# A change to a kernel

A Trainium2 kernel in raw Bass. Each change is traced through the code before it is run; then its result is given, and at the end why.

## The inputs

From the reference program:

~~~python
D_MODEL = 1024
BATCH = 1
SEQ = 4096
DEPTH = 1
DEC_BATCH = 1
DEC_SEQ = 32
PAST_LEN = 4096
CHUNK = 64
D_MIX = D_MODEL
D_A = D_MIX // 2
D_B = D_MIX - D_A
CONV_A = 3
CONV_B = 31
RMS_EPS = 1e-6
LN_EPS = 1e-5
D_IN = 4 * D_A + 3 * D_B
SPLITS = [D_A, 2 * D_A, 3 * D_A, 4 * D_A, 4 * D_A + D_B, 4 * D_A + 2 * D_B]
kernel_name = "hybrid_shortconv_conformerconv_stream_step"
_drawn_inputs = setup_inputs
def setup_inputs(seed: int = 0) -> dict:
    key = jax.random.key(seed)
    ks = jax.random.split(key, 14)
    f32 = jnp.float32
    return {
        "x_prompt": jax.random.normal(ks[0], (BATCH, SEQ, D_MODEL), f32),
        "x_sample": jax.random.normal(ks[1], (DEC_BATCH, DEC_SEQ, D_MODEL), f32),
        "state_conv_a": jax.random.normal(ks[2], (DEPTH, DEC_BATCH, CONV_A - 1, D_A), f32),
        "state_conv_b": 0.5 * jax.random.normal(ks[3], (DEPTH, DEC_BATCH, CONV_B - 1, D_B), f32),
        "norm_g": 1.0 + 0.02 * jax.random.normal(ks[4], (DEPTH, D_MODEL), f32),
        "w_in": jax.random.normal(ks[5], (DEPTH, D_MODEL, D_IN), f32) * D_MODEL ** -0.5,
        "conv_a_w": jax.random.normal(ks[6], (DEPTH, CONV_A, D_A), f32) * CONV_A ** -0.5,
        "conv_b_w": jax.random.normal(ks[7], (DEPTH, CONV_B, D_B), f32) * CONV_B ** -0.5,
        "conv_b_bias": 0.02 * jax.random.normal(ks[8], (DEPTH, D_B), f32),
        "ln_b_g": 1.0 + 0.02 * jax.random.normal(ks[9], (DEPTH, D_B), f32),
        "ln_b_b": 0.02 * jax.random.normal(ks[10], (DEPTH, D_B), f32),
        "w_out": jax.random.normal(ks[11], (DEPTH, D_MIX, D_MODEL), f32) * D_MIX ** -0.5,
        "final_norm_g": 1.0 + 0.02 * jax.random.normal(ks[12], (D_MODEL,), f32),
    }
def setup_inputs(seed=0):
    import zlib
    import numpy as np
    out = dict(_drawn_inputs(seed))
    spreads = {}
    factors = {'conv_b_bias': 6.37, 'ln_b_g': 8.0, 'ln_b_b': 8.0, 'final_norm_g': 2.888}
    for name, (base, spread) in spreads.items():
        noise = np.random.default_rng([zlib.crc32(name.encode()), seed]).standard_normal(out[name].shape)
        drawn = base * np.exp(spread * noise) if base else spread * noise
        out[name] = __import__('jax').numpy.asarray(drawn.astype(out[name].dtype))
    for name, factor in factors.items():
        out[name] = (out[name] * factor).astype(out[name].dtype)
    return out
~~~

## The kernel

This version passes the check below. Parts that the changes do not touch are left out, as marked.

~~~python
import concourse.bass as bass
from concourse import mybir
from contextlib import ExitStack
F32 = mybir.dt.float32
F32R = mybir.dt.float32r
I32 = mybir.dt.int32
ALU = mybir.AluOpType
ACT = mybir.ActivationFunctionType
P = 128
D = 1024
KC = D // P
DA = 512
JT = DA // P
SEQ, SAMPLE = 4096, 32
KA, KB = 3, 31
HA, HB = KA - 1, KB - 1
RMS_EPS, LN_EPS = 1e-6, 1e-5
RMS_SCALE = D ** -0.5
BLOCKS = 9
TB = 460
PAD = BLOCKS * TB - SEQ - SAMPLE
S0, P0 = PAD, PAD + SAMPLE
TOK = BLOCKS * TB
STAT_COLS = 4
STAT_ROWS = TB // STAT_COLS
HALF = KC // 2
HC = HALF * P
SECTION = {"h": 0, "b": 1, "c": 2, "z": 3, "a": 4, "g": 5, "zb": 6}
ORDER = [("ga", 0), ("zz", 0), ("hc", 0), ("ga", 1), ("bz", 0), ("hc", 1), ("bz", 1),
         ("ga", 2), ("zz", 1), ("hc", 2), ("ga", 3), ("bz", 2), ("hc", 3), ("bz", 3)]
G14 = len(ORDER)
UNITS = 5
PERIODS = UNITS * G14
II, III = G14, 4 * G14
PRODUCTS = 7 * (III - II)
# ... lines 36 to 72 left out
def numbered(ops):
    at, c = {}, 0
# ... lines 75 to 92 left out
VW, UW = 968, 928
VP, UP = HB + SAMPLE + HB, HA + SAMPLE + HA
BLK0 = TB - P0
# ... lines 96 to 108 left out
    before, after, end = {}, {}, {}
    for n in range(PERIODS):
        quota = tap_quota(n)
        before[n], after[n] = [], []
# ... lines 113 to 125 left out
OB = 512
# ... lines 127 to 132 left out
FIRST_BANK = [7, 6]
HI_ORDER = [0, 1, 3, 2, 4, 5, 6]
def build_program(nc, A):
    ctx = ExitStack()
    with ctx:
        def sb(name, shape, dt=F32, scope=ctx):
            return scope.enter_context(nc.sbuf_tensor(name, shape, dt))
# ... lines 140 to 143 left out
        def sem(name):
            return ctx.enter_context(nc.semaphore(name))
        conv_d = nc.dram_tensor("conv_spill", [DA, TOK], F32).ap()
# ... lines 147 to 149 left out
        forms_d = nc.dram_tensor("weight_forms", [G14, P, 8 * 2 * HC], F32).ap()
        ident = sb("ident", [P, P])
        mean_w, mean_w_f32 = sb_two("mean_w", [P, P])
        gain = sb("gain", [P, KC])
        wb = sb("conv_b_taps", [P, JT, KB])
        bias_b = sb("conv_b_bias_sb", [P, JT])
        wa = sb("conv_a_taps", [P, JT, KA])
        hist_b = sb("hist_b", [P, JT, HB])
        hist_a = sb("hist_a", [P, JT, HA])
        v_carry = sb("v_carry", [P, JT, HB])
        u_carry = sb("u_carry", [P, JT, HA])
        ln_g = sb("ln_g", [P, JT])
# ... lines 162 to 167 stand in the diff
        ssq = sb("row_mean_sq", [P, 2])
        mean_sq = sb("row_mean_sq_eps", [P, 2])
        rstd = sb("rstd", [P, 2])
        early = ExitStack()
        v = sb("v", [P, 2, VW], F32, early)
        acc = sb("conv_b_out", [P, 944], F32, early)
        sets = sb("sets", [P, 2, 4, TB], F32, early)
        ca = sb("conv_a_acc", [P, 2 * TB], F32, early)
# ... lines 176 to 178 left out
        xf, xf_f32 = sb_two("xf", [P, 7, 2 * HALF, TB], early)
        st = sb("x_raw", [P, 4, HALF, TB], F32, early)
        ring, ring_f32 = sb_two("w_ring", [P, 9, 2, HC], early)
# ... lines 182 to 192 left out
        cb1 = sb("conv_b_1", [P, JT, OB])
        hrow = sb("h_rows", [P, 2, D])
        raw = sb("x_rows_again", [P, 2, D])
        cb = [cb0, cb1]
        MIX = [mix1, mix2]
        MIX_F32 = [mix1_f32, mix2_f32]
        ps = ctx.enter_context(nc.psum_tensor("ps", [P, 8, 512], F32))
# ... lines 200 to 207 stand in the diff
            flat = xf_flat_f32 if f32 else xf_flat
            return flat[:, 2 * HC * a:2 * HC * b].rearrange("p (c l m) -> p c l m", c=b - a, l=2)
        def raw_weights(g, f):
            if g == 1:
                return ring_f32[:, 8, :, :] if f == 0 else row[:, :].rearrange("p (c m) -> p c m", c=2)
            at = (8 + f) * 2 * HC
            return xf_flat_f32[:, at:at + 2 * HC].rearrange("p (c m) -> p c m", c=2)
# ... lines 215 to 229 left out
        def out_pair(s):
            return ps[:, 2 * s:2 * s + 2, :].rearrange("p b t -> p (b t)")
        def slot_of(q):
            return (q + 4) % 9
# ... lines 234 to 249 stand in the diff
        x01_lo = sem("x01_lo")
        st_in = [sem(f"x_raw_in_{x}") for x in range(4)]
        rows_in = sem("x_row_in")
        row_sq = sem("x_row_squared")
        x_ms = sem("x_mean_square_eps")
# ... lines 255 to 261 left out
        xf_lo = sem("x_form_lo")
        x8_hi = sem("x8_hi")
        x8_lo = sem("x8_lo")
        w_in = [[sem(f"w_raw_in_{f}_{s}") for s in range(2)] for f in range(2)]
        w_sum = sem("w_sums")
        w_hi = sem("w_hi")
        w_lo_w = sem("w_lo_of_weights")
        w_lo_s = sem("w_lo_of_sums")
        forms_out = [[sem(f"w_forms_out_{h}_{s}") for s in range(2)] for h in range(2)]
        ring_in = [sem(f"w_ring_in_{s}") for s in range(9)]
        tile_done = sem("tile_done")
        product_done = sem("product_done")
        half_done = sem("half_tile_done")
# ... lines 275 to 432 left out
        def _(sp):
            chan = lambda t: t.rearrange("(j p) k -> p j k", p=P)
            consts = [(wb[:, :, :], chan(A["conv_b_w"])), (wa[:, :, :], chan(A["conv_a_w"])),
# ... lines 436 to 448 stand in the diff
            def load_row(w, r):
# ... lines 450 to 452 left out
                need(sp, row_sq, 8 * (w - 1) + r)
                src = prompt_rows(2 * w + r // STAT_COLS)[:, r % STAT_COLS, :]
                sp.dma_start(row[0:STAT_ROWS, :], src).then_inc(rows_in, 16)
            def load_st(w, x):
                if w == 1:
                    sp.wait_ge(x01_lo, 8)
                else:
                    sp.wait_ge(xf_lo, 7 * (w - 1))
                src = A["xT"][2 * w + x // 2, :, x % 2].rearrange("p (k t) -> p k t", t=TB)
                sp.dma_start(st[:, x, :, :], src).then_inc(st_in[x], 16)
            def send_rstd(w, b):
                sp.wait_ge(x_rstd, stat_count(w, b) + 2)
                at = P * STAT_COLS * (2 * w + b)
                dst = rstd_d[0, at:at + TB].rearrange("(r c) -> r c", c=STAT_COLS)
                sp.dma_start(dst, x_rs[0:STAT_ROWS, STAT_COLS * b:STAT_COLS * (b + 1)]).then_inc(rstd_out, 16)
            def spread_rstd(w, b):
                sp.wait_ge(rstd_out, 16 * stat_count(w, b))
                need(sp, x_scaled, 8 * (stat_count(w, b) - 1))
                at = P * STAT_COLS * (2 * w + b)
# ... lines 472 to 487 left out
            def load_w(g):
# ... lines 489 to 492 left out
                for f in range(2):
                    src = A["w_in"][weight_tiles(g)[f]].rearrange("p (c m) -> p c m", c=2)
                    sp.dma_start(raw_weights(g, f), src).then_inc(w_in[f][g % 2], 16)
            def store_forms(g):
                dst = forms_d[g].rearrange("p (c l m) -> p c l m", c=8, l=2)
                sp.wait_ge(w_lo_w, 2 * g + 2)
                sp.dma_start(dst[:, 0:4], chunks(g, 0, 4).bitcast(F32)).then_inc(forms_out[0][g % 2], 16)
                sp.wait_ge(w_lo_s, 2 * g + 2)
                sp.dma_start(dst[:, 4:8], chunks(g, 4, 8).bitcast(F32)).then_inc(forms_out[1][g % 2], 16)
            def load_ring(g, c, slot):
                src = forms_d[g].rearrange("p (c l m) -> p c l m", c=8, l=2)
                sp.dma_start(ring[:, slot, :, :].bitcast(F32), src[:, c]).then_inc(ring_in[slot], 16)
            def load_form(q):
                g, i = q // 7 % G14, q % 7
                if q == 0:
                    for h in range(2):
                        for s in range(2):
                            sp.wait_ge(forms_out[h][s], 16 * 7)
                if 5 <= q < 9:
                    sp.wait_ge(tile_done, 4 * II)
                if q >= 9:
# ... lines 514 to 523 stand in the diff
                blocks = 1 if uu == 4 else 2
                cols = slice(2 * TB * uu, 2 * TB * uu + blocks * TB)
                if kind(n) == "bz":
                    sp.wait_ge(dve_made, DVE_AT[n, "z"])
                    sp.dma_start(outa_d[P * q:P * (q + 1), cols].rearrange("p (b t) -> p b t", t=TB),
                                 sets[:, s, QA:QA + blocks, :]).then_inc(spill_ab[s], 16)
                if kind(n) == "zz":
                    sp.wait_ge(act_made, ACT_AT[n, "A" if uu == 4 else "B"])
                    sp.dma_start(zb_d[2 * P * q:2 * P * q + P, cols].rearrange("p (b t) -> p b t", t=TB),
                                 sets[:, s, QA:QA + blocks, :]).then_inc(spill_ab[s], 16)
                    sp.wait_ge(act_made, ACT_AT[n, "D" if uu == 4 else "C"])
                    sp.dma_start(zb_d[2 * P * q + P:2 * P * (q + 1), cols].rearrange("p (b t) -> p b t", t=TB),
                                 sets[:, s, QD:QD + blocks, :]).then_inc(spill_dc[s], 16)
                if uu in (0, 4) and kind(n) in ("ga", "hc"):
                    stream = "sample" if uu == 0 else "prompt"
                    rows = slice(P * q, P * (q + 1))
                    if kind(n) == "ga":
                        job, at = JT * uu + q, SAMPLE if uu == 0 else TB
# ... lines 542 to 544 left out
                    else:
                        at = SAMPLE if uu == 0 else TB
                        sp.wait_ge(dve_made, DVE_AT[n, "u1s" if uu == 0 else "u1"])
                        sp.dma_start(A[f"new_a_{stream}"][rows, :], u[:, at:at + HA]).then_inc(u_state, 16)
            def store_conv(job):
# ... lines 550 to 555 left out
                else:
                    at = 2 * TB * uu
# ... lines 558 to 562 left out
            def load_wo(e):
                if e == 0:
                    sp.wait_ge(product_done, PRODUCTS)
                need(sp, wo_hi, e - 1)
                sp.dma_start(wo_f32[:, e, 1, :], A["w_out"][P * e:P * (e + 1), :]).then_inc(wo_in[e % 2], 16)
            def load_first(dst, dram, L, j, arrived):
                src = dram[P * j:P * (j + 1), ln_cols(L):ln_cols(L) + OB]
                sp.dma_start(dst[:, j, :], src).then_inc(arrived, 16)
            def first_loads(g, half):
# ... lines 572 to 577 left out
                if g == 4 and half == 0:
                    for s in range(2):
                        sp.wait_ge(spill_ab[s], ab_sent(2 * G14 + s))
                        sp.wait_ge(spill_dc[s], dc_sent(2 * G14 + s))
                if g in (4, 5):
# ... lines 583 to 588 stand in the diff
                sp.wait_ge(ln, ln_event(L - 2, LN_OPS))
                w = ln_width(L)
                src = conv_d.rearrange("(j p) t -> p j t", p=P)[:, :, bass.ds(ln_cols(L), w)]
                sp.dma_start(cb[s][:, :, 0:w], src).then_inc(cb_in[s], 16)
            def load_mix(L, s):
                if not isinstance(L, int) or L >= 2:
                    sp.wait_ge(out_done, RT * (L - 1))
                w = ln_width(L)
# ... lines 597 to 611 stand in the diff
            load_w(2)
            for dst, src in consts:
                sp.dma_start(dst, src).then_inc(const_in, 16)
# ... lines 615 to 628 left out
            for n in range(II, III):
                if n == II:
                    for q in range(5, 9):
                        load_form(q)
                for i in range(7):
                    if i == 0:
                        prepare_x(n, True)
                    if i == 1:
                        store_convs(n)
# ... lines 638 to 647 stand in the diff
                    load_wo(g)
                for c in range(4):
                    if c == 1:
# ... lines 651 to 658 stand in the diff
                if isinstance(R, int) and R == SAMPLE_ROWS:
                    return A[f"{name}_sample"]
                return A[f"{name}_prompt"][bass.ds(P * R, P), :]
            def load_residual(R, s, rows):
                need(sp, h_done, R - 1)
                src = rows_of(R, "x")
                sp.dma_start(raw[0:rows, s, :], src).then_inc(res_in[s], 16)
            def store_y(R, s, rows):
                sp.wait_ge(y_done, R + 1)
                sp.dma_start(rows_of(R, "y"), hrow[0:rows, s, :]).then_inc(y_out[s], 16)
# ... lines 669 to 678 left out
            sp.wait_ge(half_done, 4 * G14)
# ... lines 680 to 682 left out
            sp.dma_start(fgain[:, :], A["final_norm_g"].to_broadcast([P, D])).then_inc(fg_in, 16)
# ... lines 684 to 692 left out
            run_steps(sp, step)
            sp.wait_ge(y_out[0], 16 * (SEQ // P // 2 + 1))
# ... lines 695 to 705 stand in the diff
                pool.wait_ge(h_sumsq, count)
                pool.tensor_tensor(mean_sq[0:rows, r:r + 1], ssq[0:rows, r:r + 1], eps[0:rows, :],
                                   ALU.add).then_inc(h_ms, 1)
                pool.wait_ge(h_ms, count)
                pool.tensor_tensor(rstd[0:rows, r:r + 1], mean_sq[0:rows, r:r + 1],
# ... lines 711 to 723 stand in the diff
                part = st[:, e // HALF, e % HALF, :]
                pool.tensor_tensor(part, part, spread[:, 0:TB], ALU.mult).then_inc(x_scaled, 1)
            def prepare_x(n):
                w, g = unit(n) + 1, n % G14
                if w > 4:
# ... lines 729 to 735 stand in the diff
                    for x in range(e, e + 4):
                        x_scale(w, x)
# ... lines 738 to 744 stand in the diff
                w11, w12, w21, w22 = [raw_chunk(g, c) for c in range(4)]
                pool.tensor_tensor(low(4), w21, w22, ALU.add).then_inc(w_sum, 1)
# ... lines 747 to 749 left out
                pool.wait_ge(w_sum, 4 * g + 3)
                pool.tensor_tensor(low(7), w12, low(5), ALU.subtract).then_inc(w_sum, 1)
            def sums_low(g):
                pool.wait_ge(w_sum, 4 * g + 4)
                for h in range(2):
                    pool.wait_ge(w_hi, 4 * g + 3 + h)
                    pool.tensor_tensor(chunks(g, 4 + 2 * h, 6 + 2 * h)[:, :, 1, :],
                                       chunks(g, 4 + 2 * h, 6 + 2 * h, True)[:, :, 1, :],
                                       chunks(g, 4 + 2 * h, 6 + 2 * h)[:, :, 0, :].bitcast(F32),
                                       ALU.subtract).then_inc(w_lo_s, 1)
            def edges(n):
                uu, q = unit(n), which(n)
                job = JT * uu + q
                if kind(n) == "ga":
                    wait_v_free(pool, job)
                    to = v[:, job % 2, 0:HB]
                    if uu == 0:
                        pool.wait_ge(const_in, 112)
                        pool.tensor_copy(to, hist_b[:, q, :]).then_inc(pool_made, 1)
                        pool.memset(v[:, job % 2, HB + SAMPLE:VP], 0.0).then_inc(pool_made, 1)
                    else:
                        pool.wait_ge(pool_made, POOL_AT[n - G14, "carry"])
                        pool.tensor_copy(to, v_carry[:, q, :]).then_inc(pool_made, 1)
                if kind(n) == "hc":
                    wait_u_free(pool, n)
                    if uu == 0:
                        pool.tensor_copy(u[:, 0:HA], hist_a[:, q, :]).then_inc(pool_made, 1)
                        pool.memset(u[:, HA + SAMPLE:UP], 0.0).then_inc(pool_made, 1)
# ... lines 778 to 797 left out
            def carry(n):
# ... lines 799 to 802 left out
                if kind(n) == "ga":
                    at = VW - HB if uu == 0 else 2 * TB
                    pool.tensor_copy(v_carry[:, q, :], v[:, q % 2, at:at + HB]).then_inc(pool_made, 1)
                else:
                    at = UP + BLK0 + TB - HA if uu == 0 else 2 * TB
# ... lines 808 to 814 left out
            def sums(L, s):
# ... lines 816 to 819 left out
                pool.tensor_tensor(ta[:, :, 0:w], cb[s][:, 0:2, 0:w], cb[s][:, 2:4, 0:w],
                                   ALU.add).then_inc(ln_sum, 1)
                pool.wait_ge(ln_sum, 2 * L + 1)
                pool.tensor_tensor(ta[:, 0, 0:w], ta[:, 0, 0:w], ta[:, 1, 0:w], ALU.add).then_inc(ln_sum, 1)
# ... lines 824 to 832 left out
                                   MIX[s][:, 1, 0:JT, 0:w].bitcast(F32), ALU.subtract).then_inc(a_lo, 1)
            def out_weight_low(e):
# ... lines 835 to 846 stand in the diff
                edges(n - 1)
# ... lines 848 to 852 left out
            for n in range(II, III):
# ... lines 854 to 876 left out
            def step(L, s):
                for r, (R, rs, rows) in enumerate(row_tiles(L)):
                    row_rstd(rs, rows, R + 1)
# ... lines 880 to 883 left out
                        sum_low(L + 2)
# ... lines 885 to 895 stand in the diff
                act.activation(row[0:STAT_ROWS, :], row[0:STAT_ROWS, :], ACT.Square, scale=RMS_SCALE,
                               accum_out=x_sq_sum[0:STAT_ROWS, r:r + 1]).then_inc(row_sq, 1)
            def times_gain(w, e):
                x = e // HALF
                k = e % KC
                act.wait_ge(st_in[x], 16 * (w + 1))
                part = st[:, x, e % HALF, :]
                act.activation(part, part, ACT.Copy, scale=gain[:, k:k + 1]).then_inc(x_gain, 1)
# ... lines 904 to 912 left out
            def weight_high(g, p):
                if p < 2:
                    wait_chunks_free(act, g)
                    act.wait_ge(w_in[p][g % 2], 16 * (g // 2 + 1))
                    of = raw_weights(g, p)
                else:
                    act.wait_ge(w_sum, 4 * g + 2 * p - 2)
                    of = chunks(g, 2 * p, 2 * p + 2, True)[:, :, 1, :]
# ... lines 921 to 928 stand in the diff
                x_slot_free(act, w, i)
                src = {P1: (x_scaled, 16 * (w - 1) + 4, 0), P2: (x_scaled, 16 * (w - 1) + 8, 1),
                       P3: (x_scaled, 16 * w, 3), P5: (xf_sum, 4 * w - 3, None), P7: (xf_sum, 4 * w - 2, 2),
                       P6: (xf_sum, 4 * w - 1, 0), P4: (xf_sum, 4 * w, 1)}[i]
                act.wait_ge(src[0], src[1])
                for h in range(2):
                    k = slice(2 * h, 2 * h + 2)
                    of = xf_f32[:, i, HALF + 2 * h:HALF + 2 * h + 2, :] if src[2] is None else st[:, src[2], k, :]
                    act.activation(xf[:, i, k, :], of, ACT.Copy).then_inc(xf_hi, 1)
            def x8_high(r):
                act.wait_ge(x_scaled, 48 + 4 * (r // 2) + 4)
                act.wait_ge(product_done, product(III - 1, P1))
                act.activation(xf[:, 0, 2 * r:2 * r + 2, :], st[:, r // 2, 2 * (r % 2):2 * (r % 2) + 2, :],
                               ACT.Copy).then_inc(x8_hi, 1)
            FUNC = {"ga": ACT.Sigmoid, "zz": ACT.Silu, "hc": ACT.Copy, "bz": ACT.Silu}
            def evacuate(n, t):
                if t % 2 and kind(n) != "zz":
                    return
                wait_tile(act, n, t)
                (wait_a_free, wait_d_free, wait_b_free, wait_c_free)[t](act, n)
                act.activation(sets[:, n % 2, QUARTER[TILE_QUARTER[t]], :], ps[:, bank_of(n, t), 0:TB],
                               FUNC[kind(n)]).then_inc(act_made, 1)
            def copy(n, i, quarter, copied):
                bank = set_banks(n)[0 if i == P5 else 2]
                act.wait_ge(product_done, product(n, i))
                act.activation(sets[:, n % 2, quarter, :], ps[:, bank, 0:TB], ACT.Copy).then_inc(copied, 1)
            def gate_in_place(n):
# ... lines 956 to 958 left out
                for x, name in enumerate(act_ops(n)):
# ... lines 960 to 963 left out
                    else:
                        act.wait_ge(c22_made, n - II + 1)
                        src = ps[:, set_banks(n)[2], 0:TB] if name == "D" else q
                        if name == "D":
                            act.wait_ge(product_done, product(n, P4))
                        act.activation(q, src, FUNC[kind(n)]).then_inc(act_made, 1)
            def out_weight_high(e):
                act.wait_ge(wo_in[e % 2], 16 * (e // 2 + 1))
                act.activation(wo[:, e, 0, :], wo_f32[:, e, 1, :], ACT.Copy).then_inc(wo_hi, 1)
# ... lines 973 to 978 stand in the diff
                w = ln_width(L)
                act.wait_ge(ln, ln_event(L, 1))
                act.activation(tb[:, :, 0:w], cb[s][:, 0:2, 0:w], ACT.Square).then_inc(ln_sq, 1)
                act.wait_ge(ln_mean, L + 1)
                act.activation(ta[:, :, 0:w], cb[s][:, 2:4, 0:w], ACT.Square).then_inc(ln_sq, 1)
            def sum_high(L):
                w = ln_width(L)
                act.wait_ge(ln_sum, 2 * L + 2)
                act.activation(ta_split[:, 1, 0:w], ta[:, 0, 0:w], ACT.Copy).then_inc(ln_sum_hi, 1)
            def var_high(L):
                w = ln_width(L)
                act.wait_ge(ln, ln_event(L, 3))
                act.activation(tb_split[:, 1, 0:w], tb[:, 0, 0:w], ACT.Copy).then_inc(ln_var_hi, 1)
            def silus(L, s):
                w = ln_width(L)
                act.wait_ge(ln, ln_event(L, 16))
                for j in range(JT):
                    act.activation(cb[s][:, j, 0:w], cb[s][:, j, 0:w], ACT.Silu, scale=ln_g[:, j:j + 1],
                                   bias=ln_b[:, j:j + 1]).then_inc(ln_silu, 1)
            def mixed_b_high(L, s):
# ... lines 999 to 1020 stand in the diff
            weight_high(1, 3)
            evacuate(0, 2)
            for n in range(1, II):
                last_unit = n == II - 1
                if n == 1:
                    evacuate(n, 0)
                    evacuate(n, 1)
# ... lines 1028 to 1100 left out
            def row_square_out(R, s, rows):
                act.wait_ge(h_done, R + 1)
                act.activation(out_pair(2)[0:rows, :], hrow[0:rows, s, :], ACT.Square, scale=RMS_SCALE,
                               accum_out=ssq[0:rows, s:s + 1]).then_inc(h_sumsq, 1)
# ... lines 1105 to 1112 left out
                    if more(L, 2) and r == 1:
                        sum_high(L + 2)
# ... lines 1115 to 1120 stand in the diff
                for k in range(KC):
                    if k % HALF == 0:
                        dve.wait_ge(st_in[2 * b + k // HALF], 16)
                    part = st[:, 2 * b + k // HALF, k % HALF, :]
                    dve.scalar_tensor_tensor(part, part, gain[:, k:k + 1], ps[:, FIRST_BANK[b], 0:TB],
                                             ALU.mult, ALU.mult).then_inc(x01_scaled, 1)
            def first_x_low(b):
                for r in range(4):
                    dve.wait_ge(x01_hi, 4 * b + r + 1)
                    dve.tensor_tensor(standing_x(b, 1, 2 * r, 2 * r + 2),
                                      st[:, 2 * b + r // 2, 2 * (r % 2):2 * (r % 2) + 2, :],
                                      standing_x(b, 0, 2 * r, 2 * r + 2).bitcast(F32),
                                      ALU.subtract).then_inc(x01_lo, 1)
            def weights_low(g):
                for f in range(2):
                    dve.wait_ge(w_hi, 4 * g + f + 1)
                    dve.tensor_tensor(chunks(g, 2 * f, 2 * f + 2)[:, :, 1, :], raw_weights(g, f),
                                      chunks(g, 2 * f, 2 * f + 2)[:, :, 0, :].bitcast(F32),
                                      ALU.subtract).then_inc(w_lo_w, 1)
            def form_sum(w, step):
                if step == 0:
                    x_slot_free(dve, w, P5)
                    dve.wait_ge(x_scaled, 16 * w)
                    dve.tensor_tensor(xf_f32[:, P5, HALF:, :], st[:, 2, :, :], st[:, 0, :, :],
# ... lines 1145 to 1150 left out
                elif step == 2:
                    dve.wait_ge(xf_lo, 7 * (w - 1) + P1 + 1)
                    dve.tensor_tensor(st[:, 0, :, :], st[:, 2, :, :], st[:, 0, :, :], ALU.add).then_inc(xf_sum, 1)
# ... lines 1154 to 1157 left out
            def form_low(w, i):
                dve.wait_ge(xf_hi, 14 * (w - 1) + 2 * HI_ORDER.index(i) + 2)
                src = {P1: 0, P2: 1, P3: 3, P7: 2, P6: 0, P4: 1}.get(i)
                of = xf_f32[:, P5, HALF:, :] if i == P5 else st[:, src, :, :]
# ... lines 1162 to 1192 left out
                first_tile_made(n, "A")
# ... lines 1194 to 1318 left out
            def b_low(L, s):
                w = ln_width(L)
                dve.wait_ge(b_hi, L + 1)
# ... lines 1322 to 1334 stand in the diff
                taps(TAPS_BEFORE[n])
                if n + 1 < II:
                    weights_low(n + 1)
# ... lines 1338 to 1430 left out
        def _(pe):
            def split_product(out, terms, start=True, stop=True, goes_on=False):
                mm = None
                for x, (ahi, alo, bhi, blo) in enumerate(terms):
                    pe.matmul(out, ahi, bhi, start=(start and x == 0), stop=False, skip_group_check=goes_on)
                    pe.matmul(out, ahi, blo, start=False, stop=False, skip_group_check=goes_on)
# ... lines 1437 to 1442 stand in the diff
                for c in range(STAT_COLS):
                    col = STAT_COLS * b + c
                    mm = pe.matmul(to[:, c, :], x_rs[0:STAT_ROWS, col:col + 1].to_broadcast([STAT_ROWS, P]),
                                   ident[0:STAT_ROWS, 0:STAT_ROWS], start=True, stop=True)
                mm.then_inc(first_spread, 1)
            def weight_cols(chunk, k):
                cols = slice(P * k, P * (k + 1))
                return chunk[:, 0, cols], chunk[:, 1, cols]
            def standing_tile(n, t):
# ... lines 1452 to 1456 left out
                for r in range(4):
                    if n == 0 and f == 0:
                        pe.wait_ge(x01_lo, 4 * b + r + 1)
# ... lines 1460 to 1463 left out
                    mm = split_product(ps[:, bank_of(n, t), 0:TB], terms, r == 0, r == 3)
# ... lines 1465 to 1500 left out
            def late_tile(n, t):
# ... lines 1502 to 1510 left out
                elif g == 2:
                    wait_evacuated(pe, III - 1, 1)
                else:
                    wait_evacuated(pe, n - 3, t)
                for h in range(2):
# ... lines 1516 to 1518 left out
                    pe.wait_ge(ring_in[late_slot(r)], late_weights_in(r))
                    terms = [(*weight_cols(ring[:, late_slot(r), :, :], k), xf[:, 0, HALF * h + k, :],
                              xf[:, 1, HALF * h + k, :]) for k in range(HALF)]
                    split_product(ps[:, bank_of(n, t), 0:TB], terms, h == 0, h == 1).then_inc(half_done, 1)
            def channel_mean(L, split, done):
                w, dst = ln_width(L), ps[:, STAT_BANK, :]
# ... lines 1525 to 1527 left out
                pe.wait_ge(ln_sum_lo, L + 1)
                channel_mean(L, ta_split, ln_mean)
# ... lines 1530 to 1540 stand in the diff
                    strassen_product(n, i)
            for n in range(III, PERIODS):
                if n == III + 5:
# ... lines 1544 to 1546 left out
                if n == III + 8:
# ... lines 1548 to 1550 left out
            def rows_out(L, s, r, R, rs):
# ... lines 1552 to 1555 left out
                for half_d in range(2):
                    cols = slice(512 * half_d, 512 * half_d + 512)
# ... lines 1558 to 1561 left out
                    mm = split_product(ps[:, 2 * rs + half_d, :], terms)
# ... lines 1563 to 1575 left out
def kernel(**inputs):
# ... lines 1577 to 1585 left out
    rows = _np.concatenate([sample[:PAD], sample, g["x_prompt"][0]])
# ... lines 1587 to 1593 left out
        "norm_g": by_tile(g["norm_g"][0]),
# ... lines 1595 to 1609 left out
    A, feed = {}, {}
    for name, a in arrays.items():
        feed[f"in_{name}"] = a
        A[name] = nc.dram_tensor(f"in_{name}", a.shape, _mybir.dt.from_np(a.dtype), kind="ExternalInput").ap()
    for name, shape in outs.items():
        A[name] = nc.dram_tensor(f"out_{name}", shape, F32, kind="ExternalOutput").ap()
# ... lines 1616 to 1620 left out
~~~

## The check

Each version is built for the chip and then run in the instruction-level simulator with its race detector on. The run must end, and the outputs must be finite and agree with the reference within bounds. A version can fail by a data race, a semaphore race, a deadlock, NaN or inf, wrong values, a read of memory that it has not written, or a refusal by the build. The simulator fills memory that was never written with NaN and refuses most reads of bytes that still belong to an earlier tile. The race detector takes semaphore waits and drains, with what follows from them, as order. Queue order serves between TensorE's matmuls and transposes, except in the row-tile case below; on another engine it does not order a compute instruction's write after an earlier compute instruction's read, whatever the distance. It also counts as data races, when nothing orders them, two engines on one PSUM bank and 32-partition quadrant, reads included; two matmuls from different row tiles of one tiling mode into one bank and quadrant; and two Pool instructions in which different Q7 cores both read or both write the same 16 partitions, the cores being counted from each operand's start partition. A wait on an engine's compute instruction covers its earlier compute instructions. Most reads of SBUF or PSUM bytes last written under another tensor's name are refused, padding included.

## Change 1, to the kernel above

~~~diff
--- before.py
+++ after.py
@@ -162,6 +162,7 @@
         ln_b = sb("ln_b", [P, JT])
         minus_half = sb("minus_half", [P, 1])
         eps = sb("rms_eps", [P, 1])
+        ones = sb("ones", [P, 1])
         x_sq_sum = sb("x_mean_square", [P, 2 * STAT_COLS])
         x_var = sb("x_mean_square_eps", [P, 2 * STAT_COLS])
         x_rs = sb("x_rstd_columns", [P, 2 * STAT_COLS])
@@ -200,8 +201,11 @@
         acc_ps = ps[:, ACC_BANK:ACC_BANK + 2, :].rearrange("p b t -> p (b t)")
         xf_flat = xf[:, :, :, :].rearrange("p s k t -> p (s k t)")
         xf_flat_f32 = xf_f32[:, :, :, :].rearrange("p s k t -> p (s k t)")
-        first_rows = [xf_flat_f32[:, 5 * 2 * HALF * TB:5 * 2 * HALF * TB + 4 * D].rearrange("p (c d) -> p c d", c=4),
-                      ring_f32[:, 4:8, :, :].rearrange("p c l m -> p c (l m)")]
+        first_squares = [xf_f32[:, 6, :, :],
+                         ring_f32[:, 4:8, :, :].rearrange("p c l m -> p (c l m)")[:, 0:2 * HALF * TB]
+                         .rearrange("p (k t) -> p k t", t=TB)]
+        def first_stats(b):
+            return ps[0:STAT_ROWS, FIRST_BANK[b], 0:STAT_COLS]
         def chunks(g, a, b, f32=False):
             if g % 2:
                 return (ring_f32 if f32 else ring)[:, a:b, :, :]
@@ -234,16 +238,24 @@
         def weights_in(q):
             return 16 * (q // 9 + 1)
         def late_slot(r):
-            return 5 + r % 4
+            return slot_of(PRODUCTS + r) if r < 28 else 5 + r % 4
         def late_weights_in(r):
-            return 16 * (33 + r // 4 + 1)
+            slot = late_slot(r)
+            return 16 * (len([q for q in range(PRODUCTS) if slot_of(q) == slot])
+                         + len([x for x in range(r + 1) if late_slot(x) == slot]))
+        def late_after(p):
+            if p < 19:
+                return p + 9
+            if 22 <= p < 26:
+                return p + 6
+            return p + 4 if 28 <= p < 4 * G14 - 4 else None
         const_in = sem("const_in")
         gain_in = sem("norm_g_in")
         ready0 = sem("pool_consts_ready")
         mean_w_ready = sem("mean_weights_ready")
-        rows0_in = [sem(f"first_rows_in_{h}") for h in range(2)]
-        rows1_in = sem("second_rows_in")
-        first_sq = sem("first_rows_squared")
+        first_sq = sem("first_blocks_squared")
+        first_sum = sem("first_squares_summed")
+        first_stat = sem("first_mean_squares")
         first_spread = sem("first_rstd_spread")
         x01_scaled = sem("x01_scaled")
         x01_hi = sem("x01_hi")
@@ -436,13 +448,6 @@
                       (hist_b[:, :, :], chan(A["state_conv_b"])), (hist_a[:, :, :], chan(A["state_conv_a"])),
                       (bias_b[:, :], A["conv_b_bias"]),
                       (ln_g[:, :], A["ln_b_g"]), (ln_b[:, :], A["ln_b_b"])]
-            def load_first_rows(h):
-                for at, src, a, count in ((0, "x_sample", 0, PAD), (PAD, "x_sample", 0, SAMPLE),
-                                          (P0, "x_prompt", 0, BLK0)):
-                    src = A[src][a:a + count, :].rearrange("(r c) d -> r c d", c=STAT_COLS)
-                    r = at // STAT_COLS
-                    sp.dma_start(first_rows[0][r:r + count // STAT_COLS, 2 * h:2 * h + 2, :],
-                                 src[:, 2 * h:2 * h + 2, :]).then_inc(rows0_in[h], 16)
             def prompt_rows(b):
                 at = BLK0 + TB * (b - 1)
                 return A["x_prompt"][at:at + TB, :].rearrange("(r c) d -> r c d", c=STAT_COLS)
@@ -514,10 +519,10 @@
                     sp.wait_ge(product_done, q - 8)
                 load_ring(g, CHUNK_OF[i], slot_of(q))
             def load_late(r):
-                if r < 4:
-                    sp.wait_ge(product_done, PRODUCTS - 4 + r)
+                if r < 9:
+                    sp.wait_ge(product_done, PRODUCTS + r - 8)
                 else:
-                    sp.wait_ge(half_done, r - 3)
+                    sp.wait_ge(half_done, r - 8 if r < 28 else (r - 5 if r < 32 else r - 3))
                 load_ring(r // 4, r % 4, late_slot(r))
             def spill(n):
                 uu, q, s = unit(n), which(n), n % 2
@@ -583,6 +588,8 @@
                     load_first(mix1_f32[:, 0, 0:JT, :], outa_d, 0, j, first_oa)
                 if g in (6, 7):
                     load_first(mix1_f32[:, 0, JT:, :], zb_d, 0, j, first_zt)
+                if g == 8 and half == 0:
+                    sp.wait_ge(half_done, 22)
                 if g in (8, 9):
                     load_first(cb1, conv_d, 1, j, first_cb[1])
             def load_cb(L, s):
@@ -597,15 +604,12 @@
                 for at, dram, arrived in ((0, outa_d, oa_in), (JT, zb_d, zt_in)):
                     src = dram.rearrange("(j p) t -> p j t", p=P)[:, :, bass.ds(ln_cols(L), w)]
                     sp.dma_start(MIX_F32[s][:, 0, at:at + JT, 0:w], src).then_inc(arrived[s], 16)
-            load_first_rows(0)
-            load_first_rows(1)
-            sp.dma_start(gain[:, :], A["norm_g"]).then_inc(gain_in, 16)
             for x in range(2):
                 src = A["xT"][0, :, x].rearrange("p (k t) -> p k t", t=TB)
                 sp.dma_start(st[:, x, :, :], src).then_inc(st_in[x], 16)
+            sp.dma_start(gain[:, :], A["norm_g"]).then_inc(gain_in, 16)
             load_w(0)
             load_w(1)
-            sp.dma_start(first_rows[1][0:STAT_ROWS, :, :], prompt_rows(1)).then_inc(rows1_in, 16)
             for x in range(2, 4):
                 src = A["xT"][1, :, x % 2].rearrange("p (k t) -> p k t", t=TB)
                 sp.dma_start(st[:, x, :, :], src).then_inc(st_in[x], 16)
@@ -638,10 +642,11 @@
                     if i == 4:
                         spill(n - 1)
                         prepare_x(n, False)
-                    if 7 * (n - II) + i + 9 < PRODUCTS:
-                        load_form(7 * (n - II) + i + 9)
-                    if n == III - 1 and 2 <= i <= 5:
-                        load_late(i - 2)
+                    q = 7 * (n - II) + i + 9
+                    if q < PRODUCTS:
+                        load_form(q)
+                    else:
+                        load_late(q - PRODUCTS)
             for n in range(III, PERIODS):
                 g = n - III
                 if g < KC:
@@ -651,8 +656,8 @@
                         store_convs(n)
                     if c == 2:
                         spill(n - 1)
-                    if 4 * g + c + 4 < 4 * G14:
-                        load_late(4 * g + c + 4)
+                    if late_after(4 * g + c) is not None:
+                        load_late(late_after(4 * g + c))
                     if c in (0, 2):
                         first_loads(g, c // 2)
             def rows_of(R, name):
@@ -695,11 +700,12 @@
             sp.wait_ge(y_out[1], 16 * (SEQ // P // 2))
         @block.gpsimd
         def _(pool):
+            pool.memset(ones[:, :], 1.0).then_inc(ready0, 1)
             pool.memset(eps[:, :], RMS_EPS).then_inc(ready0, 1)
             pool.memset(minus_half[:, :], -0.5).then_inc(ready0, 1)
             pool.memset(mean_w_f32[:, :], 1.0 / DA).then_inc(ready0, 1)
             pool.memset(ident[:, :], 0.0).then_inc(ready0, 1)
-            pool.wait_ge(ready0, 4)
+            pool.wait_ge(ready0, 5)
             pool.affine_select(out=ident[:, :], in_=ident[:, :], compare_op=ALU.not_equal, fill=1.0,
                                base=0, pattern=[[-1, P]], channel_multiplier=1).then_inc(ready0, 1)
             def row_rstd(r, rows, count):
@@ -711,13 +717,16 @@
                                    minus_half[0:rows, :], ALU.pow).then_inc(h_rstd, 1)
             def x_row_rstd(b, count):
                 cols = slice(STAT_COLS * b, STAT_COLS * (b + 1))
-                pool.tensor_tensor(x_var[0:STAT_ROWS, cols], x_sq_sum[0:STAT_ROWS, cols],
-                                   eps[0:STAT_ROWS, :].to_broadcast([STAT_ROWS, STAT_COLS]), ALU.add).then_inc(x_ms, 1)
                 pool.wait_ge(x_ms, count)
                 need(pool, rstd_out, 16 * (count - 4))
                 pool.tensor_tensor(x_rs[0:STAT_ROWS, cols], x_var[0:STAT_ROWS, cols],
                                    minus_half[0:STAT_ROWS, :].to_broadcast([STAT_ROWS, STAT_COLS]),
                                    ALU.pow).then_inc(x_rstd, 1)
+            def x_mean_square(w, b):
+                cols = slice(STAT_COLS * b, STAT_COLS * (b + 1))
+                pool.wait_ge(row_sq, 8 * (w - 1) + STAT_COLS * (b + 1))
+                pool.tensor_tensor(x_var[0:STAT_ROWS, cols], x_sq_sum[0:STAT_ROWS, cols],
+                                   eps[0:STAT_ROWS, :].to_broadcast([STAT_ROWS, STAT_COLS]), ALU.add).then_inc(x_ms, 1)
             def x_scale(w, e):
                 pool.wait_ge(x_gain, 16 * (w - 1) + e + 1)
                 pool.wait_ge(x_spread, 16 * stat_count(w, e // KC))
@@ -729,7 +738,7 @@
                     return
                 if g == 5 or (g == 9 and w < 4):
                     b = (g - 5) // 4
-                    pool.wait_ge(row_sq, 8 * (w - 1) + STAT_COLS * (b + 1))
+                    x_mean_square(w, b)
                     x_row_rstd(b, stat_count(w, b) + 2)
                 if g in (6, 7) or (g in (10, 11) and w < 4):
                     e = {6: 0, 7: 4, 10: 8, 11: 12}[g]
@@ -738,7 +747,7 @@
             def weight_sums(g):
                 wait_chunks_free(pool, g)
                 if g == 1:
-                    pool.wait_ge(first_sq, 8)
+                    pool.wait_ge(first_stat, 2)
                 for f in range(2):
                     pool.wait_ge(w_in[f][g % 2], 16 * (g // 2 + 1))
                 low = lambda c: chunks(g, c, c + 1, True)[:, 0, 1, :]
@@ -835,12 +844,11 @@
                 pool.wait_ge(wo_hi, e + 1)
                 pool.tensor_tensor(wo[:, e, 1, :], wo_f32[:, e, 1, :], wo[:, e, 0, :].bitcast(F32),
                                    ALU.subtract).then_inc(wo_lo, 1)
-            pool.wait_ge(first_sq, 4)
             x_row_rstd(0, 1)
+            pool.wait_ge(x01_lo, 4)
             weight_sums(0)
+            x_row_rstd(1, 2)
             sums_low(0)
-            pool.wait_ge(first_sq, 8)
-            x_row_rstd(1, 2)
             weight_sums(1)
             sums_low(1)
             for n in range(1, II):
@@ -885,11 +893,14 @@
             run_steps(pool, step)
         @block.scalar
         def _(act):
-            def first_square(b, c):
-                rows = first_rows[b][0:STAT_ROWS, c, :]
-                act.activation(rows, rows, ACT.Square, scale=RMS_SCALE,
-                               accum_out=x_sq_sum[0:STAT_ROWS, STAT_COLS * b + c:STAT_COLS * b + c + 1]
-                               ).then_inc(first_sq, 1)
+            def first_square(b, h):
+                act.wait_ge(st_in[2 * b + h], 16)
+                act.activation(first_squares[b][:, HALF * h:HALF * (h + 1), :], st[:, 2 * b + h, :, :], ACT.Square,
+                               scale=RMS_SCALE).then_inc(first_sq, 1)
+            def first_mean_square(b):
+                act.wait_ge(first_stat, b + 1)
+                act.activation(x_var[0:STAT_ROWS, STAT_COLS * b:STAT_COLS * (b + 1)], first_stats(b), ACT.Identity,
+                               bias=eps[0:STAT_ROWS, :]).then_inc(x_ms, 1)
             def row_square(w, r):
                 act.wait_ge(rows_in, 16 * (8 * (w - 1) + r + 1))
                 act.wait_ge(x_ms, 2 * (w - 1) + r // STAT_COLS + 1)
@@ -921,8 +932,6 @@
                 act.activation(chunks(g, 2 * p, 2 * p + 2)[:, :, 0, :], of, ACT.Copy).then_inc(w_hi, 1)
             def first_x_high(b, r):
                 act.wait_ge(x01_scaled, KC * b + 2 * r + 2)
-                if b:
-                    act.wait_ge(first_sq, 4)
                 act.activation(standing_x(b, 0, 2 * r, 2 * r + 2), st[:, 2 * b + r // 2, 2 * (r % 2):2 * (r % 2) + 2, :],
                                ACT.Copy).then_inc(x01_hi, 1)
             def form_high(w, i):
@@ -973,6 +982,8 @@
             def mixed_a_high(L, s):
                 w = ln_width(L)
                 wait_mix(act, first_oa, oa_in, L, s)
+                if isinstance(L, int) and L == 0:
+                    act.wait_ge(half_done, 28)
                 act.activation(MIX[s][:, 1, 0:JT, 0:w], MIX_F32[s][:, 0, 0:JT, 0:w],
                                ACT.Copy).then_inc(a_hi, 1)
             def squares(L, s):
@@ -999,22 +1010,22 @@
                 w = ln_width(L)
                 act.wait_ge(ln, ln_event(L, 17))
                 act.activation(MIX[s][:, 1, JT:, 0:w], cb[s][:, :, 0:w], ACT.Copy).then_inc(b_hi, 1)
-            for c in range(STAT_COLS):
-                if c % 2 == 0:
-                    act.wait_ge(rows0_in[c // 2], 48)
-                first_square(0, c)
+            first_square(0, 0)
+            first_square(0, 1)
             weight_high(0, 0)
             weight_high(0, 1)
+            act.wait_ge(ready0, 6)
+            first_mean_square(0)
             for r in range(4):
                 first_x_high(0, r)
+            weight_high(1, 0)
+            weight_high(1, 1)
+            first_square(1, 0)
+            first_square(1, 1)
+            evacuate(0, 0)
+            first_mean_square(1)
             weight_high(0, 2)
             weight_high(0, 3)
-            weight_high(1, 0)
-            weight_high(1, 1)
-            act.wait_ge(rows1_in, 16)
-            for c in range(STAT_COLS):
-                first_square(1, c)
-            evacuate(0, 0)
             for r in range(4):
                 first_x_high(1, r)
             weight_high(1, 2)
@@ -1115,6 +1126,16 @@
             run_steps(act, step)
         @block.vector
         def _(dve):
+            def first_sums(b):
+                sq = first_squares[b]
+                for h in range(2):
+                    dve.wait_ge(first_sq, 2 * b + h + 1)
+                    a = HALF * h
+                    dve.tensor_tensor(sq[:, a:a + 2], sq[:, a:a + 2], sq[:, a + 2:a + 4], ALU.add).then_inc(first_sum, 1)
+                dve.wait_ge(first_sum, 4 * b + 2)
+                dve.tensor_tensor(sq[:, 0:2], sq[:, 0:2], sq[:, HALF:HALF + 2], ALU.add).then_inc(first_sum, 1)
+                dve.wait_ge(first_sum, 4 * b + 3)
+                dve.tensor_tensor(sq[:, 0:1], sq[:, 0:1], sq[:, 1:2], ALU.add).then_inc(first_sum, 1)
             def first_x_scale(b):
                 dve.wait_ge(gain_in, 16)
                 dve.wait_ge(first_spread, b + 1)
@@ -1322,13 +1343,15 @@
                 chained(L, 18, lambda: dve.tensor_tensor(MIX[s][:, 0, JT:, 0:w], cb[s][:, :, 0:w],
                                                          MIX[s][:, 1, JT:, 0:w].bitcast(F32), ALU.subtract))
             first_ln = {5: centre, 6: square_sums, 7: var_low, 8: normalise, 10: gate, 12: b_low}
+            first_sums(0)
+            weights_low(0)
             first_x_scale(0)
-            weights_low(0)
             first_x_low(0)
             weights_low(1)
+            first_sums(1)
             first_x_scale(1)
             first_x_low(1)
-            dve.wait_ge(ready0, 5)
+            dve.wait_ge(ready0, 6)
             dve.tensor_copy(mean_w[:, :], mean_w_f32[:, :]).then_inc(mean_w_ready, 1)
             dve.wait_ge(const_in, 112)
             for n in range(1, II):
@@ -1437,6 +1460,12 @@
                     mm = pe.matmul(out, alo, bhi, start=False, stop=(stop and x == len(terms) - 1),
                                    skip_group_check=goes_on)
                 return mm
+            def first_statistics(b):
+                pe.wait_ge(first_sum, 4 * b + 4)
+                sq = first_squares[b][:, 0, :].rearrange("p (r c) -> p c r", c=STAT_COLS)
+                for c in range(STAT_COLS):
+                    mm = pe.matmul(first_stats(b)[:, c:c + 1], sq[:, c, :], ones[:, :], start=True, stop=True)
+                mm.then_inc(first_stat, 1)
             def first_rstd(b):
                 pe.wait_ge(x_rstd, b + 1)
                 to = ps[:, FIRST_BANK[b], 0:TB].rearrange("p (r c) -> p c r", c=STAT_COLS)
@@ -1530,11 +1559,14 @@
             def var(L):
                 pe.wait_ge(ln, ln_event(L, 4))
                 channel_mean(L, tb_split, ln_var)
-            pe.wait_ge(ready0, 5)
+            pe.wait_ge(ready0, 6)
+            first_statistics(0)
             first_rstd(0)
             for n, t in TILE_AT:
                 standing_tile(n, t)
                 if (n, t) == (0, 1):
+                    first_statistics(1)
+                if (n, t) == (1, 0):
                     first_rstd(1)
             for n in range(II, III):
                 for i in range(7):
~~~

### Trace

1. The hunks, in the diff's order.
- `ones` is a new [P, 1] SBUF tensor, 4 bytes a partition.
- `first_rows` goes. `first_squares` (xf slot 6, and a view of ring slots 4 to 7) and `first_stats` (PSUM banks 7 and 6, columns 0 to 3) come.
- `late_slot`, `late_weights_in` and `late_after` re-plan the nine ring slots. `rows0_in` and `rows1_in` go; `first_sum` and `first_stat` come.
- SP: the first row loads go, `gain` loads later, `load_late` has new thresholds, and a wait `half_done` 22 is added.
- Pool: a fifth memset, `x_mean_square` split out, and a new start order.
- ACT: new squares, mean square and start order, and a wait `half_done` 28.
- DVE: `first_sums` and a new start order. PE: `first_statistics`, and `first_rstd(1)` moved.

2. `ready0`. The memsets are ones, eps, minus_half, mean_w_f32 and ident, so 5. `pool.wait_ge(ready0, 5)` precedes the select, which makes 6. PE, DVE and ACT wait for 6. `ones` is therefore written before `first_statistics(0)`. This closes.

3. `first_squares[0]`. `xf` is [P, 7, 8, 460], so `xf_f32[:, 6, :, :]` is [128, 8, 460]. `HALF * h:HALF * (h + 1)` takes 4 planes, matching `st[:, 2 * b + h, :, :]` at [128, 4, 460]. It starts at column 6*3680 = 22080; the forms of group 0 end at 8192 and its raw weights at 10240. `standing_x` is left out. Its block 1 writes nevertheless come after ACT's `first_mean_square(0)`, which waits `first_stat` 1, the end of the PE read of the squares: ACT issues `first_x_high(1, r)` later, and DVE's `first_x_low(1)` waits on it. This closes.

4. `first_squares[1]`. Does the chain of views have the right rank? `ring` comes from `sb_two("w_ring", [P, 9, 2, HC], early)` with HC = 512. `ring_f32[:, 4:8, :, :]` is [128, 4, 2, 512]. `.rearrange("p c l m -> p c (l m)")` joins only l and m, giving [128, 4, 1024], the same 3-D view the removed `first_rows[1]` used with its separate c index.
`[:, 0:2 * HALF * TB]` then applies 0:3680 to the second dimension, whose size is 4, while the 1024 dimension stays.
Next, `.rearrange("p (k t) -> p k t", t=TB)` names two input dimensions for an access pattern of three. Even if the slice were clamped to 4, the rank would be 3, and 4 does not divide by 460. A flat [128, 4096] view would be needed for the slice to make sense. Nothing later makes it flat.
The list is evaluated eagerly in `build_program`, before any block, so the construction itself cannot be formed. This is met on every build.

5. Matmuls of `first_statistics`. For block 0, `sq[:, c, :]` is fp32 [128, 115] with a step of 4 elements, `ones` is [128, 1], and the output is [115, 1] at partition 0. K = 128, M = 115 and N = 1 fit. Each is a single matmul with start=True in its own column. The Trainium skill's page on PSUM says such a start clears bits and not data, so the earlier columns survive. ACT reads bank 7 before releasing `x_ms`, and `first_rstd(0)` waits on `x_rstd` behind that. This closes.

6. Late ring. PRODUCTS = 7*42 = 294. `slot_of(294)` = 298 % 9 = 1. For r = 0, the previous occupant is product 285, and `product_done` 294 - 8 = 286 covers it. For r = 9, `half_done` 1 covers r = 0; for r = 27, `half_done` 19 covers r = 18. At r = 28 the slot is 5, last used by r = 22, and the wait is 23. At r = 31 the slot is 8, last used by r = 25, and the wait is 26. For r = 32, `half_done` 29 covers r = 28.
`late_after` issues 9 to 27 at p = 0 to 18, 28 to 31 at p = 22 to 25, and 32 to 55 at p = 28 to 51. With 0 to 8 in the last products, each of the 56 loads is issued once. At p = 18 the load of 27 needs 19 half tiles, which are already supplied. This closes.

7. Overlays behind the late ring. The tail's addresses are left out. The added `half_done` 22 and 28 waits stand before `cb1` loads and before `mixed_a_high` for L = 0; how exactly they match the overlay cannot be summed from the printed lines.

8. ACT start order against `w_hi`. ACT now issues `weight_high` as (0,0), (0,1), (1,0), (1,1), then (0,2), (0,3). The counts are 1, 2, 3, 4, then 5, 6. DVE's `weights_low(1)` has `dve.wait_ge(w_hi, 4 * g + f + 1)`, which is 5 for f = 0. Does anything before the fifth increment depend on DVE passing this?
ACT issues `first_mean_square(1)` before `weight_high(0, 2)`, with `act.wait_ge(first_stat, b + 1)` at 2. PE gives the second `first_stat` after `pe.wait_ge(first_sum, 4 * b + 4)` at 8. DVE gives `first_sum` 5 to 8 in `first_sums(1)`, which stands after `weights_low(1)`. The chain is DVE on ACT, ACT on PE, PE on DVE: a cycle no schedule breaks.

9. The same reorder touches Pool. `sums_low(0)` waits `w_hi` 3 and 4, meant for (0,2) and (0,3), but those values are now met by (1,0) and (1,1). Pool has first to pass `x_row_rstd(1, 2)`, which needs `x_ms` 2, so this is behind the cycle of step 8 and is not reached.

10. `x_ms` and `x_rstd`. `first_mean_square` increments `x_ms` once per block, so counts 1 and 2 match `x_row_rstd(0, 1)` and `(1, 2)`. In `prepare_x` the `x_mean_square` call precedes `x_row_rstd`, keeping the later counts. This closes.

11. Weighing. Two faults are certain. The cycle of step 8 would hang any program that was built. Step 4 comes before it: `first_squares[1]` slices a dimension of 4 with 0:3680 and rearranges a 3-D view by a 2-D pattern, while the program is still being constructed. The forecast is a refusal at the build, with the hang as the next fault behind it.

Verdict before the run: the build refuses it (chance of passing: 2 in 100).

### Result

The version deadlocked.

~~~text
DeadlockException: Deadlock detected!
simulate(): machine quiescent with 59 timeline(s) still parked — deadlock:
  core 0 I-1465: parked on SemWait { wait: SyncWait { sync_type: semaphore, id: 117, ant_name: Some("x_mean_square_eps"), wait_mode: sem_ge_imm, wait_value: Some(2), wait_reg: None }, receive_overhead_ns: 35 }
  core 0 I-2577: parked on SemWait { wait: SyncWait { sync_type: semaphore, id: 106, ant_name: Some("first_mean_squares"), wait_mode: sem_ge_imm, wait_value: Some(2), wait_reg: None }, receive_overhead_ns: 8 }
[cut]
~~~

## Trying a fix

Step 8's cycle: I-2577, on `first_mean_squares` 2, is ACT in `first_mean_square(1)`; I-1465, on `x_mean_square_eps` 2, is Pool in `x_row_rstd(1, 2)`. The message is cut before DVE and PE. Restoring group order on ACT also mends step 9's `w_hi` counts.

~~~diff
--- before.py
+++ after.py
@@ -1019,4 +1019,6 @@
             for r in range(4):
                 first_x_high(0, r)
+            weight_high(0, 2)
+            weight_high(0, 3)
             weight_high(1, 0)
             weight_high(1, 1)
@@ -1025,6 +1027,4 @@
             evacuate(0, 0)
             first_mean_square(1)
-            weight_high(0, 2)
-            weight_high(0, 3)
             for r in range(4):
                 first_x_high(1, r)
~~~

`w_hi` 3 and 4 now belong to group 0's sums, 5 and 6 to group 1's weights, before ACT waits for `first_stat` 2. `weight_high(0, 3)` needs `w_sum` 4, which Pool supplies before `x_row_rstd(1, 2)`, so no new cycle opens. The risk is later: the re-planned ring's overlays and `half_done` 22 and 28 rest on left-out lines that the deadlock kept from running. Chance of passing: 77 in 100.

The patched version passed the check.

The run confirms that group order on ACT removes the deadlock and that no later fault stops the check; the patched version was not run on a chip. It cures the fault. The change's placement of `weight_high(0, 2)` and `weight_high(0, 3)` is given up, so ACT's squares of the second block now stand behind Pool's `weight_sums(0)`. Moving `first_sums(1)` ahead of `weights_low(1)` would break step 8's cycle, but leave step 9's counts wrong.

## Why change 1 failed

The deciding rule is in the code: a counting semaphore raised by one engine's compute instructions, as `w_hi` is by ACT's, names an instruction only by its place in that engine's issue order, and each engine's stream meets its waits in order. Before the change ACT issued all four `weight_high` calls of group 0 before those of group 1, so the counts `4 * g + p + 1` held. A chip would hang too, since no timing breaks the cycle; not run.

The trace in hindsight. Step 8 found the real cause. Step 4 went wrong and step 11 ranked it first. Step 4 quoted `"p c l m -> p (c l m)"` as `"p c (l m)"`, the ending of the removed `first_rows[1]`. The line as printed joins c, l and m into 4096 columns, so `0:2 * HALF * TB` takes 3680 of them and they split into 8 planes of 460. The build accepted it, and the patched version passes with that line unchanged. The cycle of step 8 needed only printed lines and should have carried the forecast.

Step 9's second fault is real in the counting and was masked by the hang. The patched version removes it with the same reorder, because group 0's sums are again the third and fourth increments of `w_hi`.

To carry over. When a change reorders producers that share one counting semaphore, recount which instruction each waited value now names, and follow the late one for a cycle. Before calling a view malformed, reread its pattern in the added line, not in the removed one.
